# A change to a kernel

A Trainium2 kernel in raw Bass. Each change is traced through the code before it is run; then its result is given, and at the end why.

## The inputs

From the reference program:

~~~python
D_MODEL = 1024
BATCH = 1
SEQ = 512
DEPTH = 1
CHUNK = 64
QBLK = 128
A_QBLK = CHUNK
HEAD_DIM = 64
A_HEADS = 8
A_DIM = A_HEADS * HEAD_DIM
IDX_HEADS = 8
IDX_DIM = 64
TOPK_MAX = 256
B_HEADS = 8
B_DIM = B_HEADS * HEAD_DIM
C_HEADS = 4
C_HEAD_DIM = 128
C_DIM = C_HEADS * C_HEAD_DIM
N_MEM = 256
N_BRANCH = 3
D_FF = ((8 * D_MODEL // 3 + 255) // 256) * 256
REL_BUCKETS = 32
REL_MAX_DIST = 128
EPS = 1e-6
SPLIT_SIZES = (A_DIM, A_DIM, A_DIM, IDX_HEADS * IDX_DIM, IDX_DIM, IDX_HEADS,
               B_DIM, B_DIM, B_DIM, C_DIM, N_BRANCH * D_MODEL)
N_IN = sum(SPLIT_SIZES)
DEPTH_2 = 2
N_A = DEPTH_2 // 2
N_B = DEPTH_2 - N_A
PLE_DIM = 256
ROPE_THETA = 10000.0
A_HEADS_2 = 4
A_DQK = 128
A_DV = 256
A_QK = A_HEADS_2 * A_DQK
A_VW = A_HEADS_2 * A_DV
A_CONV = 4
A_CHUNK = 64
A_COLS = 2 * A_QK + 3 * A_VW + 2 * A_HEADS_2
B_KV_HEADS = 4
B_HD = 128
DILATED_GROUPS = ((128, 1), (512, 4), (2048, 16))
B_GROUPS = len(DILATED_GROUPS)
B_QW = B_GROUPS * B_KV_HEADS * B_HD
def setup_inputs(seed=0):
    out = dict(first_inputs(seed))
    for name, value in second_inputs(seed + 1).items():
        if name != "x":
            out[name + "_2"] = value
    return out
def setup_inputs(seed=0):
    import zlib
    import numpy as np
    out = dict(_drawn_inputs(seed))
    spreads = {}
    factors = {'b_gate': 8.0,
     'g_mem': 8.0,
     'g_mix_post': 3.319,
     'g_ffn_pre': 3.147,
     'g_ffn_post': 4.719,
     'hnorm_a_2': 3.598,
     'norm_kv_2': 8.0,
     'knorm_2': 8.0,
     'norm_b_2': 8.0,
     'qnorm_b_2': 8.0,
     'ple_norm_2': 7.307}
    for name, (base, spread) in spreads.items():
        noise = np.random.default_rng([zlib.crc32(name.encode()), seed]).standard_normal(out[name].shape)
        drawn = base * np.exp(spread * noise) if base else spread * noise
        out[name] = __import__('jax').numpy.asarray(drawn.astype(out[name].dtype))
    for name, factor in factors.items():
        out[name] = (out[name] * factor).astype(out[name].dtype)
    return out
~~~

## The kernel

This version passes the check below. Parts that the changes do not touch are left out, as marked.

~~~python
from contextlib import ExitStack
import math
import numpy as np
import concourse.bass as bass
from concourse import mybir
F32 = mybir.dt.float32
F32R = mybir.dt.float32r
ALU = mybir.AluOpType
ACT = mybir.ActivationFunctionType
AX_X = mybir.AxisListType.X
ds = bass.ds
P = 128
S = 512
NT = S // P
D = 1024
KD = D // P
SLAB = 2048
HALF = 512
# ... lines 19 to 29 left out
C_BQ, C_BV, C_CQ, C_GATE = 2120, 3144, 3656, 4168
STAGES = [("mk", 2), ("mv", 2), ("cq", 2), ("ik", 1), ("iq", 2), ("aqk", 4), ("av", 2), ("bqk", 4),
          ("bv", 2), ("gate", 24), ("wout", 4), ("ffn_in", NF), ("ffn_out", NF // 2),
# ... lines 33 to 39 stand in the diff
    g = a = v = 0
    for name, n in STAGES:
        BASE[name], EV_A[name], EV_V[name] = g, a, v
        da, dv = SHARES.get(name, (n, n))
# ... lines 44 to 54 left out
NORMS = {n: i for i, n in enumerate(["mem", "x", "post", "ffn", "fpost", "a2", "g0", "kv3", "g1"])}
# ... lines 56 to 60 left out
SEAMS = {"ffnA": "ffn_in", "a2A": "gt2"}
# ... lines 62 to 82 left out
def constants():
# ... lines 84 to 99 left out
    rope = np.stack([np.cos(ang), np.sin(ang)], 1).astype(np.float32)
# ... lines 101 to 106 left out
    return {"c_sq": sq.reshape(P, -1), "c_onehot": onehot, "c_rope": rope, "c_dil": dil}
# ... lines 108 to 112 left out
BESIDE_A = [("bqk", s, 8 * s, 8) for s in range(4)]
SCORE_STEPS = [6, 7, 8, 9, 10, 11, 14, 15, 16, 17, 18, 19]
IK_W = 72
def in_step(beside, step):
    return [(stage, s, b, k) for stage, s, first, steps in beside for b in range(2) for k in range(KD)
            if first + (KD * b + k) * steps // (2 * KD) == step]
def slabs_begun(beside, step):
# ... lines 120 to 125 stand in the diff
    return 2 if j < 6 else 0
def word_of(u):
# ... lines 128 to 130 left out
def over_slabs(eng, stage, body, first=0, count=None, unroll=2):
# ... lines 132 to 143 left out
def _program(nc, A, ctx):
    SB0 = 16512
    ARENA = 115
    def place(name, kib, words, dtype=F32, parts=P):
        return nc.alloc_sbuf_tensor_at(name, [parts, words], dtype, offset=SB0 + int(kib * 1024))
    def arena(name, kib, words, dtype=F32, parts=P):
        return place(name, ARENA + kib, words, dtype, parts)
    def sem(name):
        return ctx.enter_context(nc.semaphore(name))
# ... lines 153 to 161 left out
    rope = place("rope", 104.5, NT * 128)
    gain_row = place("gain_row", 108.5, D)
# ... lines 164 to 190 left out
    ROW = NT * D
# ... lines 192 to 200 left out
    mkT, mv = arena("mkT", 64, 4 * N_MEM), arena("mv", 68, 2 * HALF)
    iqT, ikT = arena("iqT", 16, 4 * S), arena("ikT", 24, S)
# ... lines 203 to 209 stand in the diff
    sp_raw, sp_hi, sp_lo = arena("sp_raw", 77, PACK), arena("sp_hi", 87, PACK, F32R), arena("sp_lo", 58, PACK, F32R)
    sums_r = place("sums_r", 103.5, 2 * P, F32R)
    aqk_hi, aqk_lo = arena("aqk_hi", 32, 8 * S, F32R), place("aqk_lo", 0, 8 * S, F32R)
# ... lines 213 to 220 left out
    probT = [place(f"probT{a}", 99.5 + 2 * a, S) for a in range(2)]
    early_logits, early_up = (place(n, 99.5 + 2 * a, S) for a, n in enumerate(("early_logits", "early_up")))
# ... lines 223 to 232 left out
    o2, z2 = arena("o2", 33, ROW), arena("z2", 49, ROW)
# ... lines 234 to 248 left out
    q3 = [arena(f"q3{g}", 48 + 8 * g, NT * HALF) for g in range(3)]
# ... lines 250 to 256 left out
    k3R = place("k3_residues", 101.5, 4 * S)
# ... lines 258 to 261 left out
    w_own, w_other, w_gap, w_factor = ([arena(f"{n}{x}", 90 + x + 0.125 * i, 32) for x in range(2)] for i, n in enumerate(("own", "other", "gap", "factor")))
    w_joint, w_part, w_share = ([arena(f"{n}{x}", 90.5 + x + 0.0625 * i, 16) for x in range(2)] for i, n in enumerate(("joint", "part", "share")))
    prob3T = [place(f"prob3T{a}", k, S) for a, k in enumerate((80, 82, 86))]
    prob_y = place("prob_y", 84, S)
    y3_hi, y3_lo = place("y3_hi", 64, 4 * S, F32R), place("y3_lo", 72, 4 * S, F32R)
    banks = ctx.enter_context(nc.psum_tensor("banks", [P, 8, 512], F32))
# ... lines 268 to 273 left out
    ld_vec, ld_const, ld_ident, ld_vec0 = sem("ld_vec"), sem("ld_const"), sem("ld_identity"), sem("ld_first_vec")
    first_rows, first_half_hi = sem("first_rows_loaded"), sem("first_halves_hi")
    root_diag_made, root_row, mk_scaled = sem("root_diagonal_made"), sem("root_row_made"), sem("mk_scaled")
# ... lines 277 to 282 stand in the diff
    ev_a, ev_v = sem("emptied_by_scalar"), sem("emptied_by_vector")
    raw_init = sem("raw_init")
    t_done, t_hi, t_lo = sem("transposed"), sem("transposed_hi"), sem("transposed_lo")
# ... lines 286 to 291 left out
    at_log, at_neg, at_exp, at_norm = sem("logits"), sem("logits_negated"), sem("exponents"), sem("probs")
# ... lines 293 to 298 left out
    st_z, st_ln, st_sp, st_r, st_a, st_am, st_pv, st_hi, st_lo = (sem(n) for n in (
        "stick_z", "stick_ln", "stick_sp", "stick_r", "stick_a", "stick_masked", "stick_pv", "stick_hi", "stick_lo"))
# ... lines 301 to 324 left out
    def wait_tile(eng, stage, t, c=0):
        if t < NT - 1:
            eng.wait_ge(tile_done, (NT - 1) * (GROUP_NO[stage] + c) + t + 1)
        else:
            eng.wait_ge(slab_used, BASE[stage] + COUNT[stage] // GROUPS[stage] * (c + 1))
# ... lines 330 to 342 left out
    def stat_at(buf, u, s):
        x, far_unit, h, i = unit_of(u)
        at_ = 4 * (4 * far_unit + i) + 2 * s + h % 2
        return buf[x][:, at_:at_ + 1]
    def share_at(h, far_unit, i):
        at_ = 2 * (4 * far_unit + i) + h % 2
# ... lines 349 to 357 left out
    def _(sp):
        first = slot_of(raw, 0).rearrange("p (k c) -> p k c", k=KD)
        def first_slab(k0, n, loaded):
            sp.dma_start(first[:, k0:k0 + n], A["w_mem_kv"][k0 * P:(k0 + n) * P, 0:256].rearrange("(k p) c -> p k c", p=P)).then_inc(loaded, 16)
        sp.dma_start(sq[:, 0:P], A["c_sq"][:, 0:P]).then_inc(ld_ident, 16)
        first_slab(0, 4, first_rows)
        for t in range(2):
            sp.dma_start(mem_rows[:, t * D:(t + 1) * D], A["mem"][t * P:(t + 1) * P, :]).then_inc(ld_mem[t], 16)
        first_slab(4, 2, slab_in[0])
        first_slab(6, 2, slab_in[0])
        def load(stage, pieces, first=0, count=None, unroll=2):
            def body(i, s, j):
                g, slot, _ = at(BASE[stage], i, s, unroll)
                if BASE[stage] + s >= 2:
                    sp.wait_ge(lo_made, g - 1)
                for dst, src in pieces(slot, s, j):
                    sp.dma_start(dst, src).then_inc(slab_in[slot], 16)
            over_slabs(sp, stage, body, first, count, unroll)
        def columns(w, c0, rows=D, width=256):
# ... lines 377 to 382 left out
        def load_wide(stage, w, order=(0, 1, 2)):
            per = COUNT[stage] // WIDE[stage]
            for s in range(COUNT[stage]):
# ... lines 386 to 388 left out
                sp.wait_ge(lo_made, g - 1)
                for q in (0, 2):
                    sp.dma_start(dst[:, q:q + 2], w[row + q * P:row + (q + 2) * P, HALF * c:HALF * (c + 1)].rearrange("(k p) c -> p k c", p=P)
# ... lines 392 to 401 left out
        for row, v in ((40, A["norm_b_2"]), (48, A["ple_norm_2"][0]), (56, A["ple_norm_2"][1]), (V_BGATE, A["b_gate"])):
            sp.dma_start(vec_rows[row:row + v.shape[0] // P, :], v.rearrange("(k p) -> k p", p=P)).then_inc(ld_vec, 16)
        for t in (0, 2):
            sp.dma_start(R3[:, t:t + 2], A["x"][t * P:(t + 2) * P, :].rearrange("(t p) d -> p t d", p=P)).then_inc(ld_x[t // 2], 16)
            if t == 0:
                load("mv", columns(A["w_mem_kv"], HALF), 0, 1)
        sp.dma_start(sq[:, P:], A["c_sq"][:, P:]).then_inc(ld_const, 16)
# ... lines 409 to 411 left out
        load("iq", columns(w_in, C_IQ))
        load("aqk", columns(w_in, C_AQ))
# ... lines 414 to 419 stand in the diff
                branch, col0 = s % 3, (2 * i + s // 3) * P
                up = A[("w_up_a", "w_up_b", "w_up_c")[branch]]
                sp.wait_ge(lo_made, g - 1)
                sp.dma_start(slot_of(raw, slot, KD * P).rearrange("p (k c) -> p k c", k=KD),
                             w_in[:, ds(C_GATE + branch * D + col0, P)].rearrange("(k p) c -> p k c", p=P)).then_inc(slab_in[slot], 16)
                sp.dma_start(slot_of(raw, slot, 12 * P)[:, KD * P:].rearrange("p (k c) -> p k c", k=4),
                             up[:, ds(col0, P)].rearrange("(k p) c -> p k c", p=P)).then_inc(slab_in[slot], 16)
        load("wout", full_rows(A["w_out"]))
# ... lines 428 to 431 left out
        load("ffn_out", full_rows(A["w_ffn_out"]))
# ... lines 433 to 436 left out
        load("gt2", gate_pieces)
        load("qk2", columns(A["w_in_a_2"], 0))
        load_wide("v2", A["w_in_a_2"][:, 1024:2048])
        load_wide("o2", A["w_in_a_2"][:, 2048:3072])
        load_wide("z2", A["w_in_a_2"][:, 3072:4096])
# ... lines 442 to 446 left out
        sp.wait_ge(ev_a, EV_A["kv3"] + 2)
        sp.wait_ge(ev_v, EV_V["kv3"] + 6)
        sp.dma_start(v_scratch.ap().rearrange("(t p) f -> p t f", p=P), v3[:].rearrange("p (t f) -> p t f", t=NT)).then_inc(v_out, 16)
        load("z3", columns(A["w_in_b_2"], 3 * HALF))
        sp.wait_ge(v_out, 16)
        sp.wait_ge(rp_T, 12)
        sp.dma_start(v3R[:], v_scratch.ap().rearrange("(j c) f -> j (c f)", c=4)).then_inc(v_in, 16)
        load_wide("wout3", A["w_out_b_2"])
        def statistics(x):
            sp.wait_ge(dl_exp, 16 * (x + 1))
            sp.dma_start(near_scratch[x].ap().rearrange("(t p) w -> p t w", p=P), w_own[x][:, 0:16].rearrange("p (t w) -> p t w", t=NT)).then_inc(st_out, 16)
            sp.dma_start(far_scratch[x].ap().rearrange("(j c) w -> j (c w)", c=4), w_own[x][:, 16:32]).then_inc(st_out, 16)
            sp.wait_ge(st_out, 32 * (x + 1))
            sp.dma_start(w_other[x][:, 0:16].rearrange("p (t w) -> p t w", t=NT), far_scratch[x].ap().rearrange("(t p) w -> p t w", p=P)).then_inc(st_in, 16)
            sp.dma_start(w_other[x][:, 16:32], near_scratch[x].ap().rearrange("(j c) w -> j (c w)", c=4)).then_inc(st_in, 16)
# ... lines 462 to 465 left out
        for c in range(2):
            for t in range(NT):
                sp.wait_ge(r_cols, 8 + 4 * c + t + 1)
                sp.dma_start(A["out"][t * P:(t + 1) * P, HALF * c:HALF * (c + 1)], R3[:, t, HALF * c:HALF * (c + 1)]).then_inc(out_done, 16)
        sp.wait_ge(out_done, 128)
    @block.gpsimd
    def _(pool):
        pool.memset(half_neg[:], -0.5).then_inc(raw_init, 1)
        def split_lo(g0, g1):
            def one(g, slot):
                pool.wait_ge(hi_made, g + 1)
                pool.tensor_tensor(slot_of(w_lo, slot), slot_of(raw, slot), slot_of(w_hi, slot).bitcast(F32),
                                   ALU.subtract).then_inc(lo_made, 1)
# ... lines 479 to 634 left out
    def _(pe):
        def mm(out, lhsT, rhs, start, stop, **kw):
            return pe.matmul(out, lhsT, rhs, start=start, stop=stop, **kw)
# ... lines 638 to 641 left out
        def transposes(name, rows, tiles, tok_tiles=NT, first=0, first_tile=0):
# ... lines 643 to 663 left out
        def wait_slab(stage, i, s, j, unroll=2, whole=True):
# ... lines 665 to 673 left out
        def transposed_ahead(name, rows, tok_tiles=NT, begun=False):
# ... lines 675 to 689 left out
        def in_quarters(stage, s, ready=None):
# ... lines 691 to 699 left out
        def gemm_T(stage, x_hi, x_lo, kt=KD, tok=S, first=0, count=None, after=None, whole=True):
# ... lines 701 to 712 left out
        def gemm_wide(stage, c, x_hi, x_lo, half, kt=KD, ready=None, bank_free=None, between=None, after_tile=None):
            per = kt // 4
            for s in range(per):
# ... lines 716 to 720 left out
                for t in range(NT):
                    if s == 0 and bank_free is not None:
                        bank_free(t)
                    for k in range(4 * s, 4 * s + 4):
                        if t == 0 and ready is not None:
                            ready(k)
                        at_ = slice(k * S + t * P, k * S + (t + 1) * P)
# ... lines 728 to 736 left out
        def gemm_rows(stage, x_hi, x_lo, kt=KD, tok=S, width=256, first=0, count=None, after=None, between=None, whole=True, begun=0):
            def body(i, s, j, ready=None):
# ... lines 739 to 741 left out
                tiles = tok // P
                order = [(t, k) for t in range(tiles) for k in range(kt)] if tok == S else [(t, k) for k in range(kt) for t in range(tiles)]
                for t, k in order[begun:]:
# ... lines 745 to 747 left out
                    at_ = slice(k * tok + t * P, k * tok + (t + 1) * P)
# ... lines 749 to 820 left out
        U_C, U_A, U_D = 0, 16, 48
        for step in range(16 + LAG_OUT):
# ... lines 823 to 846 left out
            for j, pair, t in score_pairs(step):
# ... lines 848 to 851 left out
                for b in range(2):
                    rows = slice(64 * b, 64 * b + 64)
                    mm(banks[:, score_bank(j) + b, 0:(t + 1) * P], iqT[rows, pair * S + t * P:pair * S + (t + 1) * P],
                       ikT[rows, 0:(t + 1) * P], True, True).then_inc(x_mm, 1)
# ... lines 856 to 861 left out
        def pair_logits(n):
            pe.wait_ge(at_neg, U_A + n)
            passes = ((aqk_hi, aqk_hi), (aqk_hi, aqk_lo), (aqk_lo, aqk_hi))
            for no, (queries, keys) in enumerate(passes):
                for m in (n, n + 1):
                    h, t = head_and_tile(m)
                    rows = slice(64 * (m % 2), 64 * (m % 2) + 64)
# ... lines 869 to 871 left out
                    if no == 2:
                        ins.then_inc(at_log, 1)
        def pair_outputs(n):
            pe.wait_ge(at_trc, U_A + n + 2)
            if n == 0:
                pe.wait_ge(ev_a, EV_A["bqk"])
                pe.wait_ge(ev_v, EV_V["bqk"])
# ... lines 879 to 893 left out
        for step in range(32 + LAG_OUT):
# ... lines 895 to 917 left out
        def gate_slab(i, s):
            slot = wait_slab("gate", i, s, s + 6 * i, 6)
            gate_logits(slot, 2 * slot, 0, KD)
            gate_up(slot, 2 * slot + 1, s, 0, 4).then_inc(slab_used, 1)
        EARLY = BASE["gate"] % 2
        def early_products(first, stop):
            for n in range(first, stop):
# ... lines 925 to 931 left out
                else:
# ... lines 933 to 935 left out
                    if n == KD + 3:
                        ins.then_inc(slab_used, 1)
# ... lines 938 to 947 stand in the diff
                off = (kt - jt) * P
                ins = mm(stick_tiles(h)[jt][:, off:], sums_r[:, 0:P] if jt == kt else sums_r[:, P:2 * P],
                         part[:, TILE_AT[kt]:TILE_AT[kt] + TILE_N[kt]], False, part is sp_lo and kt == NT - 1, skip_group_check=True)
            return ins
        def stick_pair(p):
# ... lines 953 to 955 left out
            for kt in range(NT):
                for b in range(2):
                    h = 2 * p + b
                    ins = mm(banks[64 * b:64 * b + 64, 0, kt * P:], bv[:, kt * HALF + h * 64:kt * HALF + (h + 1) * 64],
                             stick_a[h % 4][:, TILE_AT[kt]:TILE_AT[kt] + TILE_N[kt]], kt == 0, kt == NT - 1, skip_group_check=True)
# ... lines 961 to 971 left out
        for step in range(1, 8 + 2):
# ... lines 973 to 1008 left out
        gate_up(1 - EARLY, 0, 1, 0, 4).then_inc(slab_used, 1)
        pe.wait_ge(lo_made, BASE["gate"] + 3)
        gate_logits(EARLY, 2 * EARLY, 0, KD)
        gate_up(EARLY, 2 * EARLY + 1, 2, 0, 4).then_inc(slab_used, 1)
# ... lines 1013 to 1017 left out
        def gemm_whole(stage, x_hi, x_lo, ready=None, ahead_of_last=None):
# ... lines 1019 to 1024 left out
            for s, products in turns:
# ... lines 1026 to 1028 left out
                for q, t in products:
# ... lines 1030 to 1038 left out
                    at_ = slice(k * S + t * P, k * S + (t + 1) * P)
# ... lines 1040 to 1056 left out
        def by_halves(name, slabs):
            for half, t0 in (("A", 0), ("B", 2)):
# ... lines 1059 to 1062 left out
                for n, (bank, blocks, weights_of, made) in enumerate(slabs):
                    for b, k in [(b, k) for k0 in (0, 4) for b in range(blocks) for k in range(k0, k0 + 4)]:
# ... lines 1065 to 1070 left out
                        at_ = slice(k * S + c.start, k * S + c.stop)
# ... lines 1072 to 1121 left out
        gemm_wide("z2", 1, h_hi, h_lo, 1, after_tile={(0, 0): gate_columns, (1, 2): lambda: head_logits(0)})
        for step in range(1, 4 + 1):
# ... lines 1124 to 1151 left out
        def gated_addition(g_name, gate_stage, plain_stage, p_hi, p_lo, between=None):
            def rows_ahead(first, count):
                for k in range(first, first + count):
                    bank = transposed_bank(g_name, k)
# ... lines 1156 to 1178 left out
                  bank_free=lambda t: pe.wait_ge(t_lo, TR["kv3"] + t + 1), after_tile={(0, 2): columns_1})
        gemm_wide("kv3", 1, hk_hi, hk_lo, 1, between=normalised_0, after_tile={(1, 1): normalised_1})
        def rope_transposes(group):
            half = (group + 1) % 2
# ... lines 1183 to 1216 left out
        def pair_of_logits(pair):
            bank = logit_bank(pair)
# ... lines 1219 to 1257 left out
        def turned(group):
# ... lines 1259 to 1262 left out
            bank = 4 + group % 2
# ... lines 1264 to 1270 left out
        def head_outputs(group):
# ... lines 1272 to 1287 left out
            else:
                if h == 0:
                    pe.wait_ge(v_in, 16)
                rows = out.rearrange("p (j c) -> p j c", c=4)
# ... lines 1292 to 1297 left out
        def head_products(k, tiles):
            pe.wait_ge(lo_made, g + 1)
            pe.wait_ge(at_lo, 8 + k + 1)
            for t in tiles:
                at_ = slice(k * S + t * P, k * S + (t + 1) * P)
# ... lines 1303 to 1331 left out
    def _(act):
# ... lines 1333 to 1336 left out
        for rows, v in ((slice(V_CONV, V_CONV + 16), A["conv_a_2"][0:2]), (slice(V_CONV + 16, V_HEAD), A["conv_a_2"][2:4])):
# ... lines 1338 to 1344 left out
        def split_hi(i, stage, s, unroll=2):
            if BASE[stage] + s + 1 >= SLABS:
                return
            g, slot, turn = at(BASE[stage], i, s + 1, unroll)
            words = {BASE["ik"]: KD * IK_W, BASE["gt2"]: KD * P}.get(BASE[stage] + s + 1, SLAB)
            act.wait_ge(slab_in[slot], 32 * (turn + 1))
            if BASE[stage] + s + 1 >= 2:
                act.wait_ge(slab_used, g - 1)
            act.activation(slot_of(w_hi, slot, words), slot_of(raw, slot, words), ACT.Copy).then_inc(hi_made, 1)
        def each_slab(stage, empty, first=0, count=None, unroll=2, split_first=True):
# ... lines 1355 to 1366 left out
        def to_T(dst, tok=S, scale=1.0, shift=0):
            def empty(i, s, j, slot):
                act.activation(dst[:, ds((2 * j + shift) * tok, tok)], banks[:, 2 * slot, 0:tok], ACT.Copy, scale=scale).then_inc(ev_a, 1)
            return empty
        def to_rows(dst, width, tiles=NT):
            rows = dst[:].rearrange("p (t d) -> p t d", d=width)
# ... lines 1373 to 1380 left out
        def sigmoid_rows(dst):
            rows = dst[:].rearrange("p (t d) -> p t d", d=D)
# ... lines 1383 to 1388 left out
        def squares(norm, t, src):
            act.activation(junk[:], src, ACT.Square, scale=D ** -0.5, accum_out=sum_at(norm, t)).then_inc(n_sq, 1)
# ... lines 1391 to 1396 left out
        def split_group(stage, c, split_first=True):
# ... lines 1398 to 1401 left out
        def sigmoid_group(stage, c, half, dst):
            for t in range(NT):
                wait_tile(act, stage, t, c)
                act.activation(dst[:, t * D + 512 * c:t * D + 512 * c + 512], banks[:, 4 * half + t, :], ACT.Sigmoid).then_inc(ev_a, 1)
        def load_p(layer):
            act.dma_start((p_rows, p_rows2)[layer][:].rearrange("p (t d) -> p t d", t=NT), A["p_2"][layer].rearrange("(t p) d -> p t d", p=P)).then_inc(ld_p, 16)
        def half_hi(name, gain, first, tiles):
            c = slice(0, 256) if name[-1] == "A" else slice(256, 512)
            for k in range(first, tiles):
                act.wait_ge(t_done, TR[name] + k + 1)
                act.activation(h_hi[:, k * S + c.start:k * S + c.stop], banks[:, transposed_bank(name, k), c], ACT.Copy,
                               scale=col[:, gain + k:gain + k + 1]).then_inc(t_hi, 1)
        def transposed_hi(name, tiles, gain, dst, tok=S, first=0):
            for k in range(first, tiles):
                n = TR[name] + k
                act.wait_ge(t_done, n + 1)
                scale = 1.0 if gain is None else col[:, gain + k:gain + k + 1]
                act.activation(dst[:, k * tok:(k + 1) * tok], banks[:, transposed_bank(name, k), 0:tok], ACT.Copy, scale=scale).then_inc(t_hi, 1)
# ... lines 1420 to 1423 left out
        def copy_probs(u, dst, n, tr=None):
# ... lines 1425 to 1427 left out
            act.activation(dst[:, 0:n], banks[:, 6, 0:n], ACT.Copy).then_inc(at_trc, 1)
        U_C, U_A, U_D = 0, 16, 48
        def first_halves(stage, s):
            g = BASE[stage] + s
            at_ = (g % 2) * SLAB
            if g >= 2:
                act.wait_ge(slab_used, g - 1)
# ... lines 1435 to 1438 left out
            act.activation(w_hi[:, at_:at_ + SLAB // 2], raw[:, at_:at_ + SLAB // 2], ACT.Copy).then_inc(first_half_hi, 1)
            if g:
                act.activation(w_hi[:, at_ + SLAB // 2:at_ + SLAB], raw[:, at_ + SLAB // 2:at_ + SLAB], ACT.Copy).then_inc(hi_made, 1)
# ... lines 1442 to 1445 left out
        act.activation(w_hi[:, SLAB // 2:SLAB], raw[:, SLAB // 2:SLAB], ACT.Copy).then_inc(hi_made, 1)
# ... lines 1447 to 1457 left out
        act.wait_ge(slab_used, BASE["mk"] + 2)
        to_T(mkT, N_MEM)(0, 1, 1, (BASE["mk"] + 1) % 2)
# ... lines 1460 to 1463 left out
        act.wait_ge(slab_used, BASE["mv"] + 1)
# ... lines 1465 to 1467 left out
        split_hi(0, "mv", 1)
        act.wait_ge(col_made, 4)
        transposed_hi("x", 4, V_GAIN["x"], h_hi)
        transposed_hi("x", KD, V_GAIN["x"], h_hi, first=4)
        act.wait_ge(slab_used, BASE["mv"] + 2)
# ... lines 1473 to 1480 stand in the diff
            for stage, s in slabs_finished(slabs, step):
                act.wait_ge(slab_used, BASE[stage] + s + 1)
                empty[stage, s](0, s, s, (BASE[stage] + s) % 2)
            for stage, s in slabs_begun(slabs, step):
                split_hi(0, stage, s)
        def index_keys(i, s, j, slot):
            act.activation(ikT[0:64, :], banks[0:64, 2 * slot, :], ACT.Copy)
            act.activation(ikT[64:128, :], banks[0:64, 2 * slot, :], ACT.Copy).then_inc(ev_a, 1)
        def index_relus(step):
            for j, pair, t in score_pairs(step):
# ... lines 1491 to 1493 left out
                for b in range(2):
                    at_ = 2 * (j % 2) + b
                    act.activation(relu[:, at_ * S:at_ * S + (t + 1) * P], banks[:, score_bank(j) + b, 0:(t + 1) * P], ACT.Relu,
                                   scale=0.125).then_inc(x_relu, 1)
        def selected_hi(i, s, j, slot):
            for b in range(2):
                ins = act.activation(aqk_hi[:, ds((2 * j + b) * S, S)], banks[:, 2 * slot + b, :], ACT.Copy,
                                     scale=0.125 if s < 2 else 1.0)
            ins.then_inc(ev_a, 1)
        each_slab("ik", index_keys)
        empty_c = {("iq", 0): to_T(iqT), ("iq", 1): to_T(iqT), ("aqk", 0): selected_hi}
        for step in range(16 + LAG_OUT):
# ... lines 1506 to 1511 left out
            if (step - LAG_OUT) % 4 == 3 and step >= LAG_OUT:
                h = (step - LAG_OUT) // 4
                act.wait_ge(at_out, U_C + 4 * h + 4)
                act.activation(yc_hi[:, h * S:(h + 1) * S], banks[:, 7, :], ACT.Copy).then_inc(at_hi, 1)
            beside(BESIDE_C, step, empty_c)
        index_relus(15 + LAG_OUT)
        beside(BESIDE_C, 16 + LAG_OUT, empty_c)
        act.wait_ge(x_acc, 24)
        act.wait_ge(bias_out, 16)
        act.dma_start(bias[:].rearrange("p (h j) -> p h j", h=8), bass.AP(scratch, 1, [[1, P], [SPAN, 8], [1, S]])).then_inc(ld_bias, 16)
# ... lines 1522 to 1528 stand in the diff
                copy_probs(u, probT[u % 2], (head_and_tile(step - LAG_T)[1] + 1) * P)
            if step < 32:
                exponents(U_A + step, prob[(U_A + step) % 4], (head_and_tile(step)[1] + 1) * P)
            if (step - LAG_OUT) % 8 == 7 and step >= LAG_OUT:
# ... lines 1533 to 1539 stand in the diff
        def chained(ins):
            links[0] += 1
            ins.then_inc(chain_a, 1)
            return links[0]
        for step in range(8 + 2):
            if step < 8:
# ... lines 1546 to 1550 left out
                for n, c in enumerate((LATER, FIRST)):
                    act.wait_ge(st_z, 2 * step + n + 1)
                    made.append(chained(act.activation(e[:, c], z[:, c], ACT.Abs)))
                for n, c in enumerate((LATER, FIRST)):
                    act.wait_ge(chain_a, made[n])
                    made[n] = chained(act.activation(e[:, c], e[:, c], ACT.Exp, scale=-1.0))
            if step == 5:
                act.wait_ge(early_gate_done, 1)
                act.activation(early_logits[:], banks[:, 1, :], ACT.Copy).then_inc(early_out, 1)
            if step == 7:
                act.wait_ge(slab_used, BASE["gate"] + 1)
                act.activation(early_up[:], banks[:, 1, :], ACT.Copy).then_inc(early_out, 1)
            for n, c in enumerate((LATER, FIRST)):
# ... lines 1564 to 1568 left out
                    act.wait_ge(st_r, 2 * h + n + 1)
                    act.activation(stick_a[h % 4][:, c], flat[:, stick_at(h) + c.start:stick_at(h) + c.stop], ACT.Exp).then_inc(st_a, 1)
# ... lines 1571 to 1576 stand in the diff
                pair = (step - 3) // 2
                if pair == 3:
                    split_hi(0, "gate", 1, 6)
                act.wait_ge(st_pv, pair + 1)
# ... lines 1581 to 1587 stand in the diff
            act.wait_ge(ev_v, EV_V["gate"] + j - 1)
            ft = 2 * i + s // 3
            act.activation(gate[slot][:], banks[:, 2 * slot, :] if logits is None else logits, ACT.Sigmoid,
                           bias=col[:, ds(V_BGATE + KD * (s % 3) + ft, 1)]).then_inc(ev_a, 1)
        def gate_slab(i, s, split=True, logits=None):
            if split:
                split_hi(i, "gate", s, 6)
            g, slot, _ = at(BASE["gate"], i, s, 6)
            act.wait_ge(slab_used, g + 1)
            gate_of(i, s, s + 6 * i, slot, logits)
        act.wait_ge(early_out, 1)
        gate_slab(0, 0, False, early_logits[:])
        gate_slab(0, 1, False, banks[:, 1, :])
# ... lines 1601 to 1606 stand in the diff
        def scaled_rows(norm, first):
            act.wait_ge(n_rs, PRE_ROOTS[norm])
            for t in range(first, NT):
                m = NT * NORMS[norm] + t
                act.activation(xs[:, t * D:(t + 1) * D], R3[:, t], ACT.Copy, scale=rstd[:, m:m + 1]).then_inc(n_xs_act, 1)
        def projection_squares(stage, post, pre, name, split_first, split_second):
            def projected(t):
                wait_tile(act, stage, t)
                act.activation(junk[:], flat[:, 1024 * t:1024 * t + 1024], ACT.Square, scale=D ** -0.5,
                               accum_out=sum_at(post, t)).then_inc(n_sq, 1)
                act.wait_ge(n_sq, squares_no(post, t, False))
            def updated(t):
                act.wait_ge(r_tile, NT * (stage == "ffn_out") + t + 1)
                act.activation(junk[:], R3[:, t], ACT.Square, scale=D ** -0.5, accum_out=sum_at(pre, t)).then_inc(n_sq, 1)
# ... lines 1621 to 1639 left out
        act.dma_start(gain_row[:], A["g_ffn_post"].partition_broadcast(P)).then_inc(ld_gain, 16)
# ... lines 1641 to 1644 left out
        for s in range(2):
            act.wait_ge(slab_used, BASE["ffn_in"] + s + 1)
# ... lines 1647 to 1652 left out
        act.wait_ge(ev_v, EV_V["gt2"])
        act.dma_start(gain_row[:, 0:P], A["knorm_2"].partition_broadcast(P)).then_inc(ld_gain, 16)
        act.dma_start(gain_row[:, P:2 * P], A["qnorm_b_2"].partition_broadcast(P)).then_inc(ld_gain, 16)
# ... lines 1656 to 1660 left out
        act.wait_ge(slab_used, BASE["qk2"])
# ... lines 1662 to 1673 left out
        for c in range(2):
            split_group("v2", c, c > 0)
            for t in (0, 2):
                wait_tile(act, "v2", t, c)
                act.activation(rows_v[:, t, 2 * c:2 * c + 2, 0:256], banks[:, 4 * (1 - c) + t, :].rearrange("p (h c) -> p h c", h=2),
                               ACT.Copy).then_inc(ev_a, 1)
# ... lines 1680 to 1685 left out
        for h in range(4):
            act.dma_start(m_all[h][:], row_scratch.ap()[h].partition_broadcast(P)).then_inc(row_in, 16)
# ... lines 1688 to 1702 left out
        act.wait_ge(slab_used, BASE["wout2"])
        load_p(0)
        for step in range(4 + 2):
# ... lines 1706 to 1760 left out
        def rope_squares(group):
            stage, c = ("kv3", 0) if group == 0 else ("q3", group - 1)
            half = 0 if group == 0 else (group + 1) % 2
            for t in range(NT):
                wait_tile(act, stage, t, c)
                m = NT * NORMS["kv3"] + t
                act.activation(rope_sq[:, t * HALF:(t + 1) * HALF], banks[:, 4 * half + t, :], ACT.Square,
                               scale=rstd[:, m:m + 1] if group == 0 else 1.0).then_inc(rp_sq, 1)
# ... lines 1769 to 1777 left out
        def rope_copies(group):
            half = (group + 1) % 2
# ... lines 1780 to 1815 left out
            wait_tile(act, "kv3", t, 1)
# ... lines 1817 to 1858 left out
    def _(dve):
# ... lines 1860 to 1864 left out
        def each_slab(stage, empty, first=0, count=None):
# ... lines 1866 to 1870 left out
        def to_T(dst, tok=S, scale=1.0):
            def empty(i, s, j, slot):
                dve.tensor_scalar(dst[:, ds((2 * j + 1) * tok, tok)], banks[:, 2 * slot + 1, 0:tok], scale, None, ALU.mult).then_inc(ev_v, 1)
            return empty
        def to_rows(dst, width, tiles=NT):
            rows = dst[:].rearrange("p (t d) -> p t d", d=width)
# ... lines 1877 to 1891 left out
        def mean_squares(norm, tiles=NT, first=0):
# ... lines 1893 to 1906 left out
        def scaled_rows(norm, root_no, src, dst, tiles=NT):
# ... lines 1908 to 1910 left out
        def half_lo(name, gain, first, tiles):
            c = slice(0, 256) if name[-1] == "A" else slice(256, 512)
            for k in range(first, tiles):
                at_ = slice(k * S + c.start, k * S + c.stop)
# ... lines 1915 to 1917 left out
        def transposed_lo(name, tiles, gain, hi, lo, tok=S, first=0):
            for k in range(first, tiles):
                n = TR[name] + k
                dve.wait_ge(t_hi, n + 1)
                scale = 1.0 if gain is None else col[:, gain + k:gain + k + 1]
# ... lines 1923 to 1932 left out
        U_C, U_A, U_D = 0, 16, 48
# ... lines 1934 to 1961 left out
        def beside(slabs, step, empty):
            for stage, s in slabs_finished(slabs, step):
                dve.wait_ge(slab_used, BASE[stage] + s + 1)
                empty[stage, s](0, s, s, (BASE[stage] + s) % 2)
# ... lines 1966 to 1969 left out
        def index_sums(step):
            for j, pair, t in score_pairs(step):
                for b in range(2):
                    h, at_ = 2 * pair + b, 2 * (j % 2) + b
# ... lines 1974 to 1990 left out
        for step in range(16 + LAG_OUT):
            index_sums(step - 2)
            if step < 16:
                u = U_C + step
                dve.wait_ge(at_log, u + 1)
# ... lines 1996 to 2008 left out
        for step in (14, 15):
# ... lines 2010 to 2020 left out
        def select(n):
            rnd, phase, t = n // 6, n // 3 % 2, 1 + n % 3
            c = slice(ROW_AT[t], ROW_AT[t] + (t + 1) * P)
# ... lines 2024 to 2033 left out
        for n, (stage, s, empty) in enumerate(to_empty):
# ... lines 2035 to 2037 left out
            if n_now == n_select:
                dve.wait_ge(selected, n_select)
                for t in range(1, NT):
                    ins = dve.tensor_scalar(score_row(t), work[:, ROW_AT[t]:ROW_AT[t] + (t + 1) * P], TAKEN, NEG, ALU.not_equal, ALU.mult)
# ... lines 2042 to 2048 stand in the diff
                n = (t + 1) * P
                dve.wait_ge(at_log, u + 1)
                dve.wait_ge(at_tr, u - 3)
                dve.wait_ge(offset_made, step + 1)
                dve.tensor_tensor_reduce(out=prob[u % 4][:, 0:n], in0=banks[:, 4 + u % 2, 0:n], in1=offset[step % 2][:, 0:n], scale=-1.0,
                                         scalar=3.0e38, op0=ALU.add, op1=ALU.min,
                                         accum_out=negmax[:, word_of(u):word_of(u) + 1]).then_inc(at_neg, 1)
            if 1 <= step <= 32:
                normalise(U_A + step - 1, prob[(U_A + step - 1) % 4], (head_and_tile(step - 1)[1] + 1) * P)
# ... lines 2058 to 2064 stand in the diff
            for n, c in enumerate((LATER, FIRST)) if step < 8 else ():
                at_z = stick_at(step)
                dve.wait_ge(st_ln, 2 * step + n + 1)
# ... lines 2068 to 2083 left out
                dve.tensor_tensor(sp_lo[:, c], sp_raw[:, c], sp_hi[:, c].bitcast(F32), ALU.subtract).then_inc(st_sl, 1)
            if step == 0:
                dve.wait_ge(slab_used, BASE["bv"] + 2)
                to_rows(bv, HALF)(0, 1, 1, (BASE["bv"] + 1) % 2)
            if step >= 3 and step % 2 == 1:
                pair = (step - 3) // 2
                dve.wait_ge(st_hi, pair + 1)
                dve.tensor_tensor(yb_lo[:, pair * S:(pair + 1) * S], banks[:, 0, :], yb_hi[:, pair * S:(pair + 1) * S].bitcast(F32),
                                  ALU.subtract).then_inc(st_lo, 1)
        def gated(i, s, up=None):
# ... lines 2094 to 2102 left out
            if branch == 2:
# ... lines 2104 to 2106 left out
                dve.tensor_tensor(lo, summed[:], hi.bitcast(F32), ALU.subtract).then_inc(lo_merged, 1)
# ... lines 2108 to 2116 left out
        def projection(stage, post, pre, gains_loaded, tiles_before, name):
            dve.wait_ge(ld_gain, gains_loaded)
# ... lines 2119 to 2123 left out
            def pre_mean(t, tiles=1):
                dve.wait_ge(n_sq, squares_no(post, t + tiles - 1, True))
# ... lines 2126 to 2187 left out
        for s in range(COUNT["qk2"]):
            slot = (BASE["qk2"] + s) % 2
            dve.wait_ge(slab_used, BASE["qk2"] + s + 1)
            for b in range(2):
                f, bank, acc = 2 * s + b, banks[:, 2 * slot + b, :], conv[b]
# ... lines 2193 to 2239 left out
        for step in range(4 + 2):
# ... lines 2241 to 2300 left out
        def rope_tables(gain):
# ... lines 2302 to 2304 left out
            for half in range(2):
                cos, sin = cos_sin[:, :, 0, :], cos_sin[:, :, 1, :]
                own, other = (gains[:, s, :].unsqueeze(1).broadcast_to([P, NT, 64]) for s in (half, 1 - half))
# ... lines 2308 to 2311 left out
        def rope_rows(group):
            dst = k3 if group == 0 else q3[group - 1]
            half = 0 if group == 0 else (group + 1) % 2
            for t in range(NT):
                bank, turned = banks[:, 4 * half + t, :], rope_u[t % 2]
# ... lines 2317 to 2337 left out
            wait_tile(dve, "kv3", t, 1)
            dve.tensor_scalar(v3[:, t * HALF:(t + 1) * HALF], banks[:, 4 + t, :], root_of("kv3", t), None, ALU.mult).then_inc(ev_v, 1)
# ... lines 2340 to 2466 left out
~~~

## The check

Each version is built for the chip and then run in the instruction-level simulator with its race detector on. The run must end, and the outputs must be finite and agree with the reference within bounds. A version can fail by a data race, a semaphore race, a deadlock, NaN or inf, wrong values, a read of memory that it has not written, or a refusal by the build. The simulator fills memory that was never written with NaN and refuses most reads of bytes that still belong to an earlier tile.

## Change 1, to the kernel above

~~~diff
--- before.py
+++ after.py
@@ -33,7 +33,7 @@
           ("gt2", 1), ("qk2", 4), ("v2", 4), ("o2", 4), ("z2", 4), ("wout2", 4), ("pp0", 1), ("pg0", 4),
           ("kv3", 4), ("q3", 6), ("z3", 2), ("wout3", 2), ("pp1", 1), ("pg1", 4)]
 WHOLE = ("wout", "ffn_out", "pp0", "pp1")
-SHARES = {"wout": (0, 1), "ffn_out": (0, 1), "pp0": (4, 4), "pp1": (4, 4), "gt2": (0, 1), "o2": (8, 0), "z2": (8, 8), "kv3": (2, 6), "q3": (0, 12), "pg0": (8, 0),
+SHARES = {"bqk": (0, 4), "wout": (0, 1), "ffn_out": (0, 1), "pp0": (4, 4), "pp1": (4, 4), "gt2": (0, 1), "o2": (8, 0), "z2": (8, 8), "kv3": (2, 6), "q3": (0, 12), "pg0": (8, 0),
           "pg1": (8, 0), "wout2": (0, 8), "wout3": (0, 8)}
 BASE, EV_A, EV_V, COUNT = {}, {}, {}, dict(STAGES)
 def _number_stages():
@@ -120,6 +120,8 @@
     return [p[:2] for p in in_step(beside, step - 1) if p[2:] == (0, 0)]
 def slabs_finished(beside, step):
     return [p[:2] for p in in_step(beside, step - 1) if p[2:] == (1, KD - 1)]
+def stick_parts(step):
+    return [(n // 2, n % 2) for n in range(8) if 8 * (n // 2 + 1) + n % 2 == step]
 def score_pairs(step):
     return [(j, j // 3, 1 + j % 3) for j, at_step in enumerate(SCORE_STEPS) if at_step == step]
 def score_bank(j):
@@ -203,7 +205,11 @@
     relu = arena("relu", 74, 4 * S)
     iw_row = arena("iw_row", 26, S, parts=8)
     masks, work = arena("masks", 48, PACK), arena("work", 53, PACK)
-    bqkT = arena("bqkT", 16, 8 * S)
+    q_stack = arena("q_stack", 16, 8 * S, F32R)
+    k_twice_hi = [[place(f"k_twice_hi{x}{b}", k, S, F32R) for b, k in enumerate(at_)] for x, at_ in enumerate(((0, 2), (4, 12)))]
+    k_twice_lo = [[place(f"k_twice_lo{x}{b}", k, S, F32R) for b, k in enumerate(at_)] for x, at_ in enumerate(((8, 10), (104.5, 106.5)))]
+    k_late_hi = [place(f"k_late_hi{x}", k, S, F32R) for x, k in enumerate((6, 14))]
+    k_late_lo = [place(f"k_late_lo{x}", k, S, F32R) for x, k in enumerate((108.5, 110.5))]
     yb_hi, yb_lo = arena("yb_hi", 16, 4 * S, F32R), arena("yb_lo", 24, 4 * S, F32R)
     bv = arena("bv", 64, NT * HALF)
     stick_a = [arena(f"stick_a{n}", k, PACK) for n, k in enumerate((72, 82, 48, 53))]
@@ -277,6 +283,7 @@
     ld_x, ld_mem = [sem("ld_x0"), sem("ld_x1")], [sem("ld_mem0"), sem("ld_mem1")]
     ld_onehot, bias_out, ld_bias, ld_gain, ld_p = (sem(n) for n in ("ld_onehot", "bias_out", "ld_bias", "ld_gain", "ld_p"))
     ld_gates, ld_late, x_again = sem("ld_gates"), sem("ld_late"), sem("x_loaded_again")
+    stick_hi_made, k_twice = sem("stick_hi_made"), [sem(f"keys_twice{n}") for n in range(3)]
     row_out, row_in = sem("stabiliser_row_out"), sem("stabiliser_rows_in")
     slab_in = [sem("slab_in0"), sem("slab_in1")]
     hi_made, lo_made, slab_used = sem("hi_made"), sem("lo_made"), sem("slab_used")
@@ -414,6 +421,12 @@
         load("av", columns(w_in, C_AV))
         load("bqk", columns(w_in, C_BQ))
         load("bv", columns(w_in, C_BV))
+        sp.wait_ge(stick_hi_made, 6)
+        sp.wait_ge(ev_v, EV_V["bqk"] + 3)
+        for x in range(2):
+            for tiles in (k_twice_hi[x], k_twice_lo[x]):
+                sp.dma_start(tiles[0][64:128, :].bitcast(F32), tiles[0][0:64, :].bitcast(F32)).then_inc(k_twice[0], 16)
+                sp.dma_start(tiles[1][0:64, :].bitcast(F32), tiles[1][64:128, :].bitcast(F32)).then_inc(k_twice[0], 16)
         with sp.Fori(0, KD // 2) as i:
             for s in range(6):
                 g, slot, _ = at(BASE["gate"], i, s, 6)
@@ -938,10 +951,13 @@
         def stick_tiles(h):
             return [flat[:, stick_at(h) + TILE_AT[kt]:stick_at(h) + TILE_AT[kt] + TILE_N[kt]] for kt in range(NT)]
         def stick_z_mm(h, tiles):
-            rows = slice(64 * (h % 2), 64 * (h % 2) + 64)
+            x, b = h // 2 % 2, h % 2
+            if h in (0, 4, 6):
+                pe.wait_ge(k_twice[h // 2 - 1 if h else 0], 128)
             for kt in tiles:
-                ins = mm(stick_tiles(h)[kt], bqkT[rows, (4 + h // 2) * S + kt * P:(4 + h // 2) * S + (kt + 1) * P],
-                         bqkT[rows, (h // 2) * S + kt * P:(h // 2 + 1) * S], kt != 3, False, skip_group_check=True)
+                queries = q_stack[:, h * S + kt * P:(h + 1) * S]
+                mm(stick_tiles(h)[kt], k_twice_hi[x][b][:, kt * P:(kt + 1) * P], queries, kt != 3, False, skip_group_check=True)
+                ins = mm(stick_tiles(h)[kt], k_twice_lo[x][b][:, kt * P:(kt + 1) * P], queries, False, False, skip_group_check=True)
             ins.then_inc(st_z, 1)
         def stick_sums(h, part, pairs):
             for jt, kt in pairs:
@@ -1473,8 +1489,6 @@
         to_rows(mv, HALF, 2)(0, 1, 1, (BASE["mv"] + 1) % 2, root_mem)
         split_hi(0, "cq", 0)
         each_slab("cq", to_T(cqT), split_first=False)
-        act.dma_start(rope[:].rearrange("p (t c) -> p t c", t=NT), A["c_rope"].rearrange("(t p) b c -> p t (b c)", p=P)).then_inc(ld_late, 16)
-        act.dma_start(gain_row[:], A["g_mix_post"].partition_broadcast(P)).then_inc(ld_gain, 16)
         for b in range(2):
             act.dma_start(gate_bias[0:4, b:b + 1], A["b_gate_a_2"][4 * b:4 * b + 4].rearrange("(h o) -> h o", o=1)).then_inc(ld_gates, 16)
         def beside(slabs, step, empty):
@@ -1522,7 +1536,21 @@
         each_slab("aqk", selected_hi, 1, 1)
         each_slab("aqk", selected_hi, 2, 2)
         each_slab("av", to_rows(av, HALF))
-        empty_a = {("bqk", s): to_T(bqkT, scale=0.125 if s < 2 else 1.0) for s in range(4)}
+        def stick_hi(s, b):
+            bank = banks[:, 2 * ((BASE["bqk"] + s) % 2) + b, :]
+            if b == 0:
+                act.wait_ge(slab_used, BASE["bqk"] + s + 1)
+            if s < 2:
+                act.activation(q_stack[0:64, (4 * s + 2 * b) * S:(4 * s + 2 * b + 1) * S], bank[0:64], ACT.Copy, scale=0.125)
+                ins = act.activation(q_stack[64:128, (4 * s + 2 * b + 1) * S:(4 * s + 2 * b + 2) * S], bank[64:128], ACT.Copy, scale=0.125)
+            elif s == 2:
+                act.wait_ge(at_log, U_A + 24)
+                act.activation(k_twice_hi[b][0][0:64, :], bank[0:64], ACT.Copy)
+                ins = act.activation(k_twice_hi[b][1][64:128, :], bank[64:128], ACT.Copy)
+            else:
+                act.wait_ge(at_log, U_A + 32)
+                ins = act.activation(k_late_hi[b][:], bank, ACT.Copy)
+            ins.then_inc(stick_hi_made, 1)
         for step in range(32 + LAG_OUT):
             if 0 <= step - LAG_T < 32:
                 u = U_A + step - LAG_T
@@ -1533,7 +1561,10 @@
                 pair = (step - LAG_OUT) // 8
                 act.wait_ge(at_out, U_A + 8 * pair + 8)
                 act.activation(ya_hi[:, pair * S:(pair + 1) * S], banks[:, 7, :], ACT.Copy).then_inc(at_hi, 1)
-            beside(BESIDE_A, step, empty_a)
+            for s, b in stick_parts(step):
+                stick_hi(s, b)
+            for stage, s in slabs_begun(BESIDE_A, step):
+                split_hi(0, stage, s)
         each_slab("bv", to_rows(bv, HALF), 0, 1)
         split_hi(0, "bv", 1)
         act.preload_act_table_set("natural_log_exp_and_others")
@@ -1571,6 +1602,12 @@
             if step == 0:
                 act.wait_ge(slab_used, BASE["bv"] + 2)
                 to_rows(bv, HALF)(0, 1, 1, (BASE["bv"] + 1) % 2)
+            if step in (1, 3):
+                x = step // 2
+                for twice, late in ((k_twice_hi[x], k_late_hi[x]), (k_twice_lo[x], k_late_lo[x])):
+                    for b in range(2):
+                        for half in range(2):
+                            act.dma_start(twice[b][64 * half:64 * half + 64, :].bitcast(F32), late[64 * b:64 * b + 64, :].bitcast(F32)).then_inc(k_twice[1 + x], 16)
             if step == 2:
                 split_hi(0, "gate", 0, 6)
             if step >= 3 and step % 2 == 1:
@@ -1581,7 +1618,7 @@
                 act.activation(yb_hi[:, pair * S:(pair + 1) * S], banks[:, 0, :], ACT.Copy).then_inc(st_hi, 1)
         act.wait_ge(st_r, 16)
         act.preload_act_table_set("sigmoid_and_others")
-        act.wait_ge(at_log, 48)
+        act.wait_ge(st_z, 16)
         def rows_again(t):
             act.dma_start(R3[:, t], A["x"][t * P:(t + 1) * P, :]).then_inc(x_again, 16)
         def gate_of(i, s, j, slot, logits=None):
@@ -1601,6 +1638,8 @@
         for s in range(2, 6):
             gate_slab(0, s)
             rows_again(s - 2)
+        act.dma_start(gain_row[:], A["g_mix_post"].partition_broadcast(P)).then_inc(ld_gain, 16)
+        act.dma_start(rope[:].rearrange("p (t c) -> p t c", t=NT), A["c_rope"].rearrange("(t p) b c -> p t (b c)", p=P)).then_inc(ld_late, 16)
         with act.Fori(1, KD // 2) as i:
             for s in range(6):
                 gate_slab(i, s)
@@ -2042,7 +2081,24 @@
                 ins.then_inc(mask_made, 1)
             dve.wait_ge(slab_used, BASE[stage] + s + 1)
             empty(0, s, s, (BASE[stage] + s) % 2)
-        empty_a = {("bqk", s): to_T(bqkT, scale=0.125 if s < 2 else 1.0) for s in range(4)}
+        def stick_low(s, b):
+            bank = banks[:, 2 * ((BASE["bqk"] + s) % 2) + b, :]
+            dve.wait_ge(stick_hi_made, 2 * s + b + 1)
+            if s == 2:
+                dve.wait_ge(at_log, U_A + 24)
+            for half in range(2) if s < 3 else ():
+                own, other = slice(64 * half, 64 * half + 64), slice(64 - 64 * half, 128 - 64 * half)
+                if s < 2:
+                    c = slice((4 * s + 2 * b + half) * S, (4 * s + 2 * b + half + 1) * S)
+                    out, high = q_stack[other, c], q_stack[own, c]
+                else:
+                    out, high = k_twice_lo[b][half][own, :], k_twice_hi[b][half][own, :]
+                ins = dve.scalar_tensor_tensor(out=out, in0=bank[own], scalar=0.125 if s < 2 else 1.0, in1=high.bitcast(F32),
+                                               op0=ALU.mult, op1=ALU.subtract)
+            if s == 3:
+                ins = dve.tensor_tensor(k_late_lo[b][:], bank, k_late_hi[b][:].bitcast(F32), ALU.subtract)
+            if b == 1:
+                ins.then_inc(ev_v, 1)
         for step in range(32 + LAG_OUT):
             if step < 32:
                 u, t = U_A + step, head_and_tile(step)[1]
@@ -2058,7 +2114,8 @@
             if (step - LAG_OUT) % 8 == 7 and step >= LAG_OUT:
                 pair = (step - LAG_OUT) // 8
                 output_lo(5 + pair, banks[:, 7, :], ya_hi, ya_lo, pair)
-            beside(BESIDE_A, step, empty_a)
+            for s, b in stick_parts(step - 1):
+                stick_low(s, b)
         each_slab("bv", to_rows(bv, HALF), 0, 1)
         dve.tensor_copy(sums_r[:], sq[:, SQ["ntri"] * P:(SQ["ntri"] + 2) * P]).then_inc(sums_made, 1)
         for step in range(8 + 2):
~~~

### Trace

1. The diff in its own order.
 - `SHARES` gains `"bqk": (0, 4)`: scalar increments of `ev_a` for bqk become 0, vector increments of `ev_v` stay 4.
 - `stick_parts(step)` is new.
 - `bqkT` (arena 16, 16 KiB) becomes `q_stack`, F32R. New key tiles `k_twice_hi/lo` and `k_late_hi/lo` sit at 0..16 and 104.5..112.5 KiB.
 - New semaphores `stick_hi_made` and `k_twice[0..2]`.
 - SP issues eight copies on `k_twice[0]`.
 - PE: `stick_z_mm` uses two F32R passes over 128 rows.
 - ACT: the `rope` and `gain_row` loads move to after the first gates; `stick_hi` replaces `to_T`; `k_twice[1]` and `k_twice[2]` copies go in steps 1 and 3; the wait on `at_log` 48 becomes `st_z` 16.
 - DVE: `stick_low` replaces `to_T`.

2. Algebra of the stack. For s < 2, block b, heads 4s+2b and 4s+2b+1: ACT writes the high part to rows 0:64 of the even head and 64:128 of the odd head. DVE has `own`/`other` = 0:64/64:128 for half 0 and 64:128/0:64 for half 1, so the low part fills the other rows. With keys held twice, the two passes give k_hi(q_hi+q_lo) + k_lo(q_hi+q_lo). The scale 0.125 is applied in both. Values close.

3. Keys. s=2, block b is key pair b: `k_twice_hi[b][0][0:64]` and `[b][1][64:128]`. SP copies tile 0 down and tile 1 up. Heads 0..3 read `x = h // 2 % 2`, `b = h % 2`, which match. s=3 gives pairs 2 and 3 in `k_late_*[b]`; heads 4,5 use x=0 and 6,7 use x=1, filled from rows `64 * b`. Indices close.

4. Counts. `k_twice[0]`: 2 x 2 x 2 copies, 16 each, is 128. `k_twice[1 + x]`: 2 x 2 x 2 copies is 128. The wait of 128 is the full count, the only value which, by the Trainium skill's DMA page, proves the data landed. Each group has its own semaphore.

5. Do new keys overwrite live `aqk_lo` (0..16 KiB)? Query pairs lie at 0,2,4,6 and key pairs at 8,10,12,14. s=2 writes 0,2,4,12,8,10 after `at_log` reaches `U_A + 24`, 24 units, heads 0..5 if eight units make a head pair as `8 * pair + 8` indicates. s=3 writes 6 and 14 after 32 units. Both engines order these: ACT waits itself, DVE waits at s=2 and through `stick_hi_made` at s=3. Closed.

6. Step ranges. `stick_parts` fires at 8,9,16,17,24,25,32,33, and DVE one later, last 34. The loops run to `32 + LAG_OUT - 1`. Score step 19 must be met by `index_relus(15 + LAG_OUT)` or earlier, so `LAG_OUT` is about 4 and step 34 is inside. Closed as far as the printed lines go.

7. Operand rules on DVE: `in0` is PSUM, `in1` SBUF, one PSUM tensor input, and no two SBUF inputs in different quadrants. The bank is read by ACT and then DVE, ordered by `stick_hi_made` at 2s+b+1. Two different blocks b use different banks. Closed.

8. PE's slot reuse with a zero ACT share: bqk slab 2 needs slab 0's banks empty. The wait lives in `wait_slab`, whose body is left out, so whether it consults the share cannot be read. DVE's increment does imply ACT's read. No finding.

9. Late copies on ACT. At step 1 ACT has waited `st_z` 3 and 4, so heads 0 and 1 have finished reading x=0; at step 3, heads 2 and 3 are finished. `k_late_lo` comes from DVE's s=3 work, which precedes its stick loop on a strict FIFO. ACT at step 0 also waits `slab_used` of bv+2, whose slot the bqk s=3 result held. The exact PE wait is left out; no fault is shown.

10. Moved loads. `gain_row` covers `k_late_lo`, `rope` covers `k_twice_lo[1][0]`. They are issued after `st_z` 16, so all z products are finished, and head 6 waited for the late copies. `rows_again` is covered likewise. 106.5..108.5 KiB lies beyond `rope` (512 words, 2 KiB) and its other users are in part left out; no finding rests on it.

11. Start flags: high pass starts with `kt != 3`, low pass accumulates before the next tile. kt=3 gets overwrite then add. Closed.

12. Other names over arena 16..32 include `yb_hi` at 16 and `yb_lo` at 24, 4*S words each. Formerly `yb_hi` pair p lay on queries of pair p and `yb_lo` pair p on keys of pair p, both dead once that pair was finished. Now `q_stack` holds head h at `h * S`. `yb_hi` pair p lies on head p, already used. `yb_lo` pair p lies on head 4+p. Is head 4 used before `yb_lo` pair 0 is written?

13. The writer: DVE at step 3 waits `st_hi` 1 and writes `yb_lo[:, 0:S]`, that is `q_stack[:, 4*S:5*S]`. `st_hi` 1 comes from ACT at step 3 after `st_pv` 1. ACT has then waited `st_z` only to 8, head 3. DVE's `st_ln` at step 3 also reaches only head 3. Neither wait names head 4 (`st_z` 9, 10).

14. The reader: `stick_z_mm(4, ...)` reads `q_stack[:, 4*S...]`. PE's loop body is left out, so its place must be inferred. Banks 0 and 1 carry outputs and early gates, leaving 3072 words for z, room for two PACKs of 1280. Head 4 thus reuses head 2's space and needs head 2's exponent read, which ACT reaches near step 3. The PE loop is `range(1, 8 + 2)`; pair 3 must then come no later than its step 9, so pair 0 by the same pattern at step 3, and z(4) naturally at step 4, after `stick_pair(0)`. Then `st_pv` 1 does not cover z(4), and DVE's write has nothing ordering it after PE's read.

15. Could z(4) stand ahead of `stick_pair(0)` on PE? Only if PE ran z a further step ahead, stalling pair 0 on head 2's exponents. That would close the race through PE's in-order matmuls. Pairs 1..3 (heads 5,6,7 at steps 5,7,9) are closed in the natural order, since z(5) precedes pair 1. Only pair 0 against head 4 is exposed.

16. Weighing: layout, counts and moved loads close. The likely first fault is the unordered DVE write of `yb_lo` pair 0 over head 4's stacked queries while PE may read them. It is probable, not certain, since PE's order is not printed. A hang through `wait_slab` is a lesser risk. A data race is the forecast.

Verdict before the run: it fails with a data race (chance of passing: 40 in 100).

### Result

The version failed with a data race.

~~~text
RaceCondition: Single-core race (core 0)
WRITE(yb_lo_110) without proper synchronization with prior op READ(q_stack_96) which is PE instruction #1716, but this WRITE is only synchronized with PE instructions through #1711.
Prior Instruction I-3389 :  PE Matmult out=[dt.float32@banks_set+1536:[[4096, 128], [1, 384]]] in=[dt.float32r@q_stack_96_set+2176:[[4096, 128], [1, 384]], dt.float32r@k_twice_lo00_101_set+128:[[512, 128], [1, 128]]] start_tensor_calc=False stop_tensor_calc=False tile_size=(128, 128) tile_position=(0, 0) 
Current Instruction I-10963 : DVE TensorTensor wait:S[stick_hi]>=1 out=[dt.float32r@yb_lo_110_set:[[2048, 128], [1, 512]]] in=[dt.float32@banks_set:[[4096, 128], [1, 512]], dt.float32@yb_hi_109_set:[[2048, 128], [1, 512]]] op=AluOpType.subtract  update:S[stick_lo]++1
~~~

## Trying a fix

Steps 12 to 15 found it. Prior PE #1716 reads `q_stack` at 2176 = 4*512 + 128, head 4 at `kt` 1; DVE writes `yb_lo` pair 0 after `st_hi` 1, which covers PE only through #1711. DVE needs `st_z` 10.

~~~diff
--- before.py
+++ after.py
@@ -2146,4 +2146,5 @@
                 pair = (step - 3) // 2
                 dve.wait_ge(st_hi, pair + 1)
+                dve.wait_ge(st_z, 2 * (4 + pair) + 2)
                 dve.tensor_tensor(yb_lo[:, pair * S:(pair + 1) * S], banks[:, 0, :], yb_hi[:, pair * S:(pair + 1) * S].bitcast(F32),
                                   ALU.subtract).then_inc(st_lo, 1)
~~~

Each head raises `st_z` twice, so counts 10, 12, 14 and 16 finish heads 4 to 7, whose queries lie under the four `yb_lo` pairs. Only count 10 is a new dependency. A deadlock follows if PE holds z(4) for `st_lo` 1 in a left-out line; that is unlikely, since pair outputs use bank 0 and z other banks. A later hidden race over the moved tiles remains possible. Chance of passing: 81 in 100.

The patched version passed the check.

The pass confirms that `st_z` 10 closes the race and that this wait causes no deadlock; it was not run on a chip. The patch cures the fault: the count is reached only after head 4's last product. The later pairs already had ACT's `st_z` waits ahead of `st_hi`. The forecast's doubt about PE rested on left-out lines.

## Why change 1 failed

The deciding rule is that a semaphore orders only what precedes its increment. The Trainium skill's architecture page says that engines run in parallel and synchronise only through semaphores.

With `bqkT`, block 4 held the keys of pair 0, read only by heads 0 and 1, whose products precede pair 0's output. In `q_stack` it holds head 4's queries, and `st_hi` 1 does not cover the last products that read them.

On a chip head 4 could therefore read overwritten queries. Not run there.

The trace in hindsight. Steps 12 and 13 decided it, and both hold: block 4 lies under `yb_lo` pair 0, and the waits of ACT and DVE stop at head 3.

Step 14 placed head 4's products after `stick_pair(0)` by inference from left-out lines. The message shows that the read lies past the PE instructions that DVE's write is ordered after, so the order imagined in step 15 did not save the version.

Step 6's value for `LAG_OUT`, step 8's `wait_slab` and, in part, step 10's unlisted users of 106.5 to 108.5 KiB rested on left-out lines. The patched version keeps all three unchanged, and the check found no fault there.

To carry over. When a buffer that later outputs overlay gets a new inner layout, recompute block by block which reader's data each later write covers, and check that the write is ordered, directly or through other engines, after that reader's last read.
